# A change to a kernel

A Trainium2 kernel in raw Bass. Each change is traced through the code before it is run; then its result is given, and at the end why.

## The inputs

From the reference program:

~~~python
D_MODEL = 1024
BATCH = 1
SEQ = 256
DEPTH = 1
HEAD_DIM = 64
A_HEADS = 8
B_HEADS = 8
IDX_HEADS = 8
IDX_DIM = 64
DILATED_PATTERNS = ((128, 1), (512, 4), (2048, 16))
TOPK_MAX = 256
D_A = A_HEADS * HEAD_DIM
D_B = B_HEADS * HEAD_DIM
D_FF = ((8 * D_MODEL + 767) // 768) * 256
ROPE_THETA = 10000.0
RMS_EPS = 1e-6
BLOCK = 128
ATTN_SCALE = HEAD_DIM ** -0.5
IDX_SCALE = (IDX_DIM ** -0.5) * (IDX_HEADS ** -0.5)
IN_SPLITS = (D_A, D_A, D_A, D_B, HEAD_DIM, HEAD_DIM, IDX_HEADS * IDX_DIM, IDX_DIM, IDX_HEADS, D_MODEL, D_MODEL)
IN_OFFSETS = tuple(int(o) for o in np.cumsum(IN_SPLITS)[:-1])
D_IN = int(sum(IN_SPLITS))
MIX_WIDTH = D_MODEL
N_HEADS = (MIX_WIDTH // 2) // HEAD_DIM
N_KV_HEADS = 2
ATTN_WIDTH = N_HEADS * HEAD_DIM
KV_WIDTH = N_KV_HEADS * HEAD_DIM
CONV_CH = MIX_WIDTH - ATTN_WIDTH
CONV_GROUPS = CONV_CH // HEAD_DIM
CONV_W = 31
IN_WIDTH = ATTN_WIDTH + 2 * KV_WIDTH + 2 * CONV_CH
Q_BLOCK = 128
GRID_W = 64
ROPE_AXIS_DIM = HEAD_DIM // 2
def setup_inputs(seed=0):
    out = dict(first_inputs(seed))
    for name, value in second_inputs(seed + 1).items():
        if name != "x":
            out[name + "_2"] = value
    return out
def setup_inputs(seed=0):
    import zlib
    import numpy as np
    out = dict(_drawn_inputs(seed))
    spreads = {}
    factors = {'norm1_g_2': 3.384,
     'q_norm_g_2': 8.0,
     'k_norm_g_2': 8.0,
     'conv_b_2': 15.24,
     'conv_ln_g_2': 13.416,
     'conv_ln_b_2': 24.819,
     'norm2_g_2': 10.3,
     'final_g_2': 8.218}
    for name, (base, spread) in spreads.items():
        noise = np.random.default_rng([zlib.crc32(name.encode()), seed]).standard_normal(out[name].shape)
        drawn = base * np.exp(spread * noise) if base else spread * noise
        out[name] = __import__('jax').numpy.asarray(drawn.astype(out[name].dtype))
    for name, factor in factors.items():
        out[name] = (out[name] * factor).astype(out[name].dtype)
    return out
~~~

## The kernel

This version passes the check below. Parts that the changes do not touch are left out, as marked.

~~~python
from contextlib import ExitStack
import numpy as np
import concourse.bass as bass
from concourse import mybir
F32 = mybir.dt.float32
F32R = mybir.dt.float32r
U32 = mybir.dt.uint32
ALU = mybir.AluOpType
ACT = mybir.ActivationFunctionType
AX_X = mybir.AxisListType.X
P = 128
T = 256
TT = T // P
D = 1024
KD = D // P
HD = 64
NH = 8
FF = 2816
KF = FF // P
TOPK = 64
TAPS = 31
PAD = (TAPS - 1) // 2
POOL_TAPS = 16
# ... lines 24 to 35 left out
NNORM = 6
# ... lines 37 to 44 left out
GRANULES = (["qi0", "qi1", "small", "qb0", "qb1", "qa0", "qa1", "ka0", "ka1", "va0", "va1"]
# ... lines 46 to 53 left out
def slot_source(n):
    name = GRANULES[n]
    kind, i = name[:-1], name[-1:]
    if kind not in WIDE:
        return None
    i, first = int(i), n - int(i)
# ... lines 60 to 76 left out
C_ID, C_COS, C_SIN, C_ACOS, C_ASIN = 0, 128, 256, 384, 512
# ... lines 78 to 110 left out
class Psum:
# ... lines 112 to 114 left out
        self.at, self.order, self.uses, self.turn = {}, [], [0] * 8, dict.fromkeys(self.POOLS, 0)
        self.started = 0
    def plan(self, pool, name, bank=None):
        if bank is None:
            bank = self.POOLS[pool][self.turn[pool] % len(self.POOLS[pool])]
            self.turn[pool] += 1
        self.at[name] = (bank, self.uses[bank])
        self.order.append(name)
        self.uses[bank] += 1
    def bank(self, name):
        return self.banks[self.at[name][0]]
    def start(self, pe, name, freed=None):
        assert self.order[self.started] == name, (self.order[self.started], name)
        self.started += 1
        b, n = self.at[name]
        if freed:
            pe.wait_ge(*freed)
        elif n:
            pe.wait_ge(self.emptied[b], n)
        return self.banks[b]
    def fill(self, ins, name):
        ins.then_inc(self.filled[self.at[name][0]], 1)
    def full(self, eng, name):
        b, n = self.at[name]
        eng.wait_ge(self.filled[b], n + 1)
        return self.banks[b]
    def empty(self, ins, name, uses=1):
        ins.then_inc(self.emptied[self.at[name][0]], uses)
    def copied(self, eng, name):
        b, n = self.at[name]
        eng.wait_ge(self.emptied[b], n + 1)
def units(kind):
    return [(kind, t, j) for t in range(TT) for j in range(NH // 2)]
def pair_of(j):
    h = 4 * (j // 2) + j % 2
    return (h, h + 2)
IDX_UNITS = [(0, (0, 2, 4, 6)), (0, (1, 3, 5, 7))] + [(1, pair_of(j)) for j in range(NH // 2)]
SCORED_AHEAD = (("A", 0), ("A", 1), ("B", 0), ("B", 1), ("G", 0), ("G", 1))
PAIRED = "ABG"
GATE_STEPS = {"A": (0, 2, 4, 6, 8), "B": (1, 4, 8), "G": ()}
def gate_beside(kind, s):
    if s in GATE_STEPS[kind]:
        return GATE_STEPS[kind].index(s) + (len(GATE_STEPS["A"]) if kind == "B" else 0)
    return None
def scored_at(kind, s):
    if kind in PAIRED:
# ... lines 161 to 163 left out
    return [u for u in steps if u < len(units(kind)) and (kind, u) not in SCORED_AHEAD]
# ... lines 165 to 168 left out
    pieces = [(t, half) for half in range(2) for t in range(TT)]
    return sorted(pieces) if i == 2 else pieces
def nkeys(kind, t):
# ... lines 172 to 177 stand in the diff
    return ("match", h, t) if h < 2 else ("match", h)
def plan_psum(ps):
    def norm(i, banks=None):
# ... lines 181 to 183 left out
    def attention(kind):
        for s in range(len(units(kind)) + 2):
            for u in scored_at(kind, s):
                ps.plan("S", ("scores",) + units(kind)[u])
            if gate_beside(kind, s) is not None:
                ps.plan("D", ("gate", gate_beside(kind, s)))
            if (kind, s) == ("A", 0):
                for u in range(2):
# ... lines 192 to 211 stand in the diff
            ps.plan("D", (block, t))
    for t in range(TT):
        ps.plan("T", ("turn", "qi", t))
    ps.plan("T", ("turn", "k"))
    for t in range(TT):
        ps.plan("D", ("qa", t))
    for t in range(TT):
        ps.plan("T", ("turn", "qb", t))
    for n in range(2):
        ps.plan("S", ("index", n))
    for t in range(TT):
        ps.plan("D", ("ka", t))
    for n in range(2, 4):
        ps.plan("S", ("index", n))
    for t in range(TT):
        ps.plan("T", ("turn", "qa", t))
    for n in range(4, 6):
        ps.plan("S", ("index", n))
    for t in range(TT):
        ps.plan("D", ("va", t))
    for t in range(TT):
        ps.plan("T", ("turn", "ka", t))
    attention("A")
    attention("B")
# ... lines 236 to 243 left out
    for i, chunk in enumerate(chunks):
        ps.plan(None, chunk, bank=FF_BANKS[i % len(FF_BANKS)])
# ... lines 246 to 261 left out
    ps.plan("T", ("turn", "k2"))
    ps.plan("T", ("turn", "q2", 0))
    ps.plan("T", ("turn", "q2", 1))
    for u in range(2):
        ps.plan("S", ("scores",) + units("G")[u])
    attention("G")
    ps.plan(None, ("out2", 0, 0), bank=0)
    ps.plan(None, ("out2", 0, 1), bank=2)
# ... lines 270 to 276 stand in the diff
    ps.plan(None, ("norm", 3, 1, 0), bank=5)
    ps.plan(None, ("query", 1, 0), bank=2)
    ps.plan(None, ("norm", 3, 1, 1), bank=0)
# ... lines 280 to 283 left out
    ps.turn["D"] = 0
# ... lines 285 to 291 left out
def kernel_body(nc, x_in, stream, consts_in, params_in, norm_final, norm2_g, final_g,
                           peer_u, peer_v, out):
    with ExitStack() as ctx:
        def sb(name, shape, dt=F32):
            return ctx.enter_context(nc.sbuf_tensor(name, shape, dt))
        def sem(name):
            return ctx.enter_context(nc.semaphore(name))
        slab = sb("slab", [P, SLAB])
        base = slab_base(nc, slab)
        def at(name, col, shape, dt=F32):
            assert col + int(np.prod(shape[1:])) <= SLAB, name
            return nc.alloc_sbuf_tensor_at(name, shape, dt, offset=base + 4 * col)
# ... lines 304 to 336 left out
        w0 = x0 + 10 * D
        halves_of_late = {3: (w0 + D, w0 + 3 * D), 4: (x0 + 3 * D, w0 + 6 * D + 512)}
        half_query = {h: [at(f"raw_late{h}_{i}", col, [P, GRAIN // 2]) for i, col in enumerate(cols)] for h, cols in halves_of_late.items()}
        query_w = {h: raw[(NSPLIT + h) % RING] for h in range(RING)}
        query_w |= {5 + i: at(f"raw_late{5 + i}", col, [P, GRAIN]) for i, col in enumerate(late_cols)}
# ... lines 342 to 348 left out
        u_rows = [at(f"u_row{i}", col, [P, D]) for i, col in enumerate(u_cols)]
        v_rows = [at(f"v_row{i}", col, [P, D]) for i, col in enumerate(v_cols)]
        assert RING == 3 and len(set(u_cols + v_cols)) == 4 * BATCHES
        assert r0 + 2048 + 128 + 256 <= x0
        X = at("residual", x0, [P, TT, D])
# ... lines 354 to 359 left out
        yT_hi = at("yT_hi", x0 + 8 * D, [P, KD, T], F32R)
        hT_whole = at("hT_whole", x0 + 4 * D, [P, KD, T])
# ... lines 362 to 380 stand in the diff
        gain2 = sb("gain2", [P, D])
        tmp = gain2[:, :].rearrange("p (b n) -> p b n", b=2)
# ... lines 383 to 385 left out
        var = sb("var", [P, 2 * NNORM])
# ... lines 387 to 394 left out
        rden = sb("rden", [P, 3, TT, NH])
# ... lines 396 to 399 left out
        c0 = w0 + 5 * D + 2 * NKEY
# ... lines 401 to 420 left out
        def table(at, t, n=HD):
# ... lines 422 to 425 left out
        for b in range(6):
            banks.append(ctx.enter_context(nc.psum_tensor(f"bank{b}", [P, 512], F32)))
        hn_tile = ctx.enter_context(nc.psum_tensor("bank6_7", [P, 1024], F32))
        banks += [hn_tile[:, 0:512], hn_tile[:, 512:1024]]
        y_bank = banks[7]
        ps = Psum(banks, filled, emptied)
# ... lines 432 to 450 left out
        rotated_done = sem("rotated_done")
        relu_used = sem("relu_used")
# ... lines 453 to 459 stand in the diff
        high_done = sem("high_done")
        split_done = sem("split_done")
# ... lines 462 to 525 left out
        def _(sp):
            def load(n):
                r, source = n % RING, slot_source(n)
                if source is None:
                    sp.dma_start(raw[r][:, :], stream[n]).then_inc(weight_in[r], 16)
                    return
                first, half = source
                sp.dma_start(raw[r][:, :].rearrange("p (g n) -> p g n", g=2),
                             stream[first:first + 2, :, half * D:(half + 1) * D].rearrange("g p n -> p g n")).then_inc(weight_in[r], 16)
            sp.dma_start(X[:, 0, :], x_in[0:P, :]).then_inc(x_in_done[0], 16)
            sp.dma_start(consts[:, 0:P], consts_in[:, 0:P]).then_inc(ident_done, 16)
            sp.dma_start(X[:, 1, :], x_in[P:2 * P, :]).then_inc(x_in_done[1], 16)
            load(0)
            sp.dma_start(params[:, :], params_in).then_inc(consts_done, 16)
            load(1)
            sp.dma_start(consts[:, P:], consts_in[:, P:]).then_inc(tables_done, 16)
            load(2)
            def load_query(h):
                if h in half_query:
                    for half, home in enumerate(half_query[h]):
                        sp.dma_start(home[:, :], stream[NSPLIT + h, :, half * GRAIN // 2:(half + 1) * GRAIN // 2]).then_inc(late_weight_in[h - RING], 16)
                    return
                sp.dma_start(query_w[h][:, :], stream[NSPLIT + h]).then_inc(
                    weight_in[(NSPLIT + h) % RING] if h < RING else late_weight_in[h - RING], 16)
            for n in range(RING, NSPLIT):
                sp.wait_ge(split_done, n - RING + 1)
                load(n)
                if GRANULES[n] == "wp2":
                    ps.full(sp, ("conv", 3))
                    load_query(5)
                    load_query(4)
            for h in range(RING):
                sp.wait_ge(split_done, NSPLIT + h - RING + 1)
                load_query(h)
                if h == 0:
                    ps.full(sp, ("probs",) + units("G")[-1])
                    load_query(3)
            sp.wait_ge(conv_out, 2)
            for h in (6, 7):
                load_query(h)
            sp.wait_ge(last_in, 16)
            for half in range(2):
                cols = slice(half * 512, (half + 1) * 512)
                sp.wait_ge(fout_done, half + 1)
                sp.dma_start(out[0:P, cols], X[:, 0, cols]).then_inc(out_done, 16)
            for half in (1, 0):
                cols = slice(half * 512, (half + 1) * 512)
                sp.wait_ge(tile1_out if half == 0 else fout_done, 1 if half == 0 else 3)
                sp.dma_start(out[P:2 * P, cols], X[:, 1, cols]).then_inc(out_done, 16)
            sp.wait_ge(out_done, 2 * 16 * TT)
        @block.tensor
        def _(pe):
            mm = nc.tensor.matmul
            parts_read = [0]
            def mm3(out_ap, left, right, first, last, resumed=False):
                mm(out_ap, left[0], right[0], start=first, stop=False, skip_group_check=resumed)
                mm(out_ap, left[0], right[1], start=False, stop=False, skip_group_check=resumed)
                return mm(out_ap, left[1], right[0], start=False, stop=last, skip_group_check=resumed)
# ... lines 584 to 698 left out
            def pair_of_ff(name, j, fresh=None):
                w = granule(f"{name}{j}", KD)
                for chunks in halves_of(fresh):
                    for c in range(2):
                        bank = ps.start(pe, (name, j, c)) if chunks[0] == 0 else ps.bank((name, j, c))
                        for k in chunks:
                            high, low = cut(w, everything, k, slice(c * P, c * P + P))
                            mm(bank[:, :].rearrange("p (s t) -> p s t", s=2), high, hT_both[:, :, k, :], start=k == 0, stop=False,
                               skip_group_check=True)
# ... lines 708 to 710 left out
            def turn(source, name, n):
                bank = ps.start(pe, name)
                for c in range(n):
                    ins = nc.tensor.transpose(bank[:, c * P:(c + 1) * P], source(c), ident)
                ps.fill(ins, name)
# ... lines 716 to 729 left out
            def index_unit(n):
                t, heads = IDX_UNITS[n]
                nk = (t + 1) * P
                bank = ps.start(pe, ("index", n))
                for i, h in enumerate(heads):
                    rows = slice(HD * (h % 2), HD * (h % 2) + HD)
                    ins = mm(bank[:, i * nk:(i + 1) * nk], qT["qi"][rows, h // 2, t * P:(t + 1) * P],
                             kT[rows, 0, 0:nk], start=True, stop=True)
                ps.fill(ins, ("index", n))
            for t in range(TT):
                ps.copied(pe, ("turn", "qi", t))
            ps.copied(pe, ("turn", "k"))
            def index_pair(first):
                for n in range(first, first + 2):
# ... lines 744 to 750 left out
            def scores(kind, index, queries, key_of, s):
                _, t, j = units(kind)[s]
                nk = nkeys(kind, t) * P
                if kind == "G" and j == 0:
                    ps.copied(pe, ("turn", "q2", t))
                freed = (exp_done, 8 * index + s - 1) if kind == "G" and s >= 2 else None
                bank = ps.start(pe, ("scores",) + units(kind)[s], freed=freed)
                for i, h in enumerate(pair_of(j)):
                    rows = slice(HD * (h % 2), HD * (h % 2) + HD)
# ... lines 760 to 766 stand in the diff
                        scores(kind, index, queries, key_of, u)
                    f = gate_beside(kind, s)
                    if f is not None:
                        pair(f"gate{f}", ("gate", f), between=first_scores if s == 0 else None)
                    if kind == "G" and s == 8:
                        mean_of_conv(1)
                    if 1 <= s < 9:
                        _, t, j = todo[s - 1]
                        nb = nkeys(kind, t)
                        pe.wait_ge(exp_done, 8 * index + s)
# ... lines 777 to 806 stand in the diff
                    pe.wait_ge(conv_done, 1)
                else:
                    pe.wait_ge(parts_added, 1)
                    ps.copied(pe, ("taps",))
                for c in range(2 * half, 2 * half + 2):
                    ins = mm(ps.bank(("mean",))[:, 0:T], mean_w, conv_a[:, c, :], start=c == 0, stop=c == CC - 1)
                if half == 1:
                    ps.fill(ins, ("mean",))
            def var_of_conv(t):
                bank = ps.start(pe, ("var", t))
                pe.wait_ge(square_done, t + 1)
                for c in range(CC):
                    ins = mm(bank[:, 0:P], mean_w, conv_b[:, c, t * P:(t + 1) * P], start=c == 0, stop=c == CC - 1)
                ps.fill(ins, ("var", t))
            def taps(steps):
                for i in steps:
                    if i == 0:
                        pe.wait_ge(tap_diag_done, 1)
                        ps.copied(pe, ("conv", 3))
                        ps.start(pe, ("taps",))
                    ins = mm(ps.bank(("taps",))[:, 0:T], tap_diag[i], conv_in[:, 3, TAPS - PE_TAPS + i:TAPS - PE_TAPS + i + T],
# ... lines 828 to 836 stand in the diff
                    for t in range(TT):
                        ps.copied(pe, ("turn", name, t))
                for t in range(TT):
                    ps.copied(pe, ("va", t))
                for t in range(TT):
                    ps.copied(pe, ("turn", "qb", t))
                for u in range(2):
                    scores("A", 0, qT["qa"], keys_of_a, u)
            def first_scores_of_b():
# ... lines 846 to 852 stand in the diff
                bank = ps.start(pe, ("up", c))
                for i in range(2):
                    if c == 0:
                        for t in range(TT):
                            ps.copied(pe, ("y", "AB"[i], t))
                    part = [x[:, 4 * i:4 * i + 4, :] for x in w]
                    ins = channels(bank, i, part, (c % 2) * P, yT, range(4 * i, 4 * i + 4), 4 * i)
                ps.fill(ins, ("up", c))
            def merged_half(half):
                for c in range(4 * half, 4 * half + 4):
                    ps.copied(pe, ("up", c))
# ... lines 864 to 870 left out
            def down_part(j, t, half):
                w = parts_of(f"dn{j}", 2)
                bank = ps.start(pe, ("down", t, half)) if j == 0 else ps.bank(("down", t, half))
                for i in range(2):
                    k = 2 * j + i
                    ins = mm3(bank[:, :], cut((ff_hi, ff_lo), everything, k, slice(t * P, (t + 1) * P)),
                              cut(w, everything, i, slice(half * 512, (half + 1) * 512)), k == 0, k == KF - 1)
# ... lines 878 to 881 left out
            last = KF // 2 - 1
# ... lines 883 to 942 left out
            def out_products(q, t, *parts):
                n, first, last = GRANULES.index(f"wp{q}"), q // 2 == 0, q // 2 == 1
# ... lines 945 to 990 left out
            def query_of_head(h):
                w = query_weights(h)
                bank = ps.start(pe, ("query", h))
                for c in range(2):
                    for k in range(KD):
                        ins = mm(bank[:, c * T:(c + 1) * T], w(k, slice(c * P, (c + 1) * P)), hT_whole[:, k, :], start=k == 0, stop=k == KD - 1)
                ps.fill(ins, ("query", h))
            def score_tile(bank, h, t, at):
                for i in range(2):
                    ins = mm(bank[:, at + i * NKEY:at + (i + 1) * NKEY], query[:, h % 2, i, t * P:(t + 1) * P], keysT[:, i, :],
                             start=True, stop=True)
                return ins
            def tile_scores(h, t, freed=None):
                ps.copied(pe, ("query", h, t))
                ps.fill(score_tile(ps.start(pe, ("match", h, t), freed=freed), h, t, 0), ("match", h, t))
            def head_scores(h):
                ps.copied(pe, ("query", h))
# ... lines 1008 to 1010 left out
                ps.fill(ins, ("match", h))
            ps.copied(pe, ("y", "G", 0))
# ... lines 1013 to 1019 left out
            ps.fill(out_products(2, 0, "low tokens"), ("out2", 0, 0))
            high_tokens(3, 0)
# ... lines 1022 to 1028 stand in the diff
                ps.start(pe, ("out2", 1, q))
                done = high_tokens(q, 1)
                if q == 1:
                    done.then_inc(low_read, 1)
            ps.copied(pe, ("y", "G", 1))
# ... lines 1034 to 1036 left out
            for q in (2, 3):
# ... lines 1038 to 1040 left out
                ps.fill(out_products(q, 1, "low tokens"), ("out2", 1, q % 2))
# ... lines 1042 to 1095 left out
        def _(act):
# ... lines 1097 to 1112 left out
            def root_of_sums(n):
                activation(column(root, n), sumsq[:, 1, n:n + 1], ACT.Sqrt, scale=1.0 / D,
                           bias=column(var, n)).then_inc(root_done, 1)
# ... lines 1116 to 1134 left out
            def both_sums():
                warm(ACT.Sqrt)
                for t, half in halves_in_order("down"):
                    first, second = TT * 2 + t, TT * 3 + t
# ... lines 1139 to 1151 left out
                    if half == 0:
                        settle(activation(column(var, second), sumsq[:, 0, second:second + 1], ACT.Identity, scale=1.0 / D,
                                          bias=column(var, second)))
                    else:
                        root_of_sums(second)
                        root_of_sums(first)
            prepared = [0]
            def prepare(name, ahead=RING - 1):
                while prepared[0] <= min(GRANULES.index(name) + ahead, NSPLIT - 1):
                    n = prepared[0]
                    act.wait_ge(weight_in[n % RING], 16 * (n // RING + 1))
                    if parts_slot(n) == RING:
                        ps.full(act, ("taps",))
                        ps.full(act, ("scores",) + units("G")[-1])
                    elif n >= RING:
                        was_read(act, n - RING)
                    activation(w_hi[parts_slot(n)][:, :], raw[n % RING][:, :], ACT.Copy).then_inc(high_done, 1)
                    prepared[0] += 1
            def high_of_norm(i, halves=range(2)):
                for piece, (t, half) in enumerate(norm_pieces(i)):
                    if half not in halves or (i, t) == (2, 0):
                        continue
                    if i == 2 and (t, half) == (1, 0):
                        prepare("conv1", 0)
                    act.wait_ge(ht_full, 4 * i + piece + 1)
# ... lines 1177 to 1183 stand in the diff
                bank = ps.full(act, name)
                ps.empty(activation(out_ap, bank[:, :].rearrange("p (c t) -> p c t", c=4), ACT.Copy, scale=scale), name)
            def index_relu(n):
# ... lines 1187 to 1189 left out
                ps.empty(activation(relu[:, n % 2, :], bank[:, :], ACT.Relu), ("index", n))
            def attention(kind, index, base):
                todo = units(kind)
                for s in range(len(todo) + 1):
                    if s < len(todo):
                        _, t, j = todo[s]
                        nk = nkeys(kind, t) * P
                        act.wait_ge(max_done, 8 * index + s + 1)
                        if s >= 2:
                            ps.full(act, ("probs",) + todo[s - 2])
                        for i, h in enumerate(pair_of(j)):
                            source = ps.bank(("scores",) + todo[s]) if kind == "G" else S_sb[:, s % 2, :]
                            ins = activation(E_sb[:, s % 2, i * nk:(i + 1) * nk], source[:, i * nk:(i + 1) * nk], ACT.Exp,
                                             bias=negmax[:, index, t, h:h + 1],
                                             accum_out=den[:, index, t, h:h + 1])
# ... lines 1205 to 1215 stand in the diff
                    if f is not None:
                        prepare(f"gate{f}")
                        bank = ps.full(act, ("gate", f))
                        ps.empty(activation(gates[:, 2 * f:2 * f + 2, :], bank[:, :].rearrange("p (c t) -> p c t", c=2),
                                            ACT.Copy), ("gate", f))
                    if s >= 1:
# ... lines 1222 to 1236 stand in the diff
                        act.wait_ge(center_done, 1)
                    else:
                        ps.copied(act, ("mean",))
                    mine = slice(t * P, (t + 1) * P)
                    activation(conv_b[:, :, mine], conv_a[:, :, mine], ACT.Square).then_inc(square_done, 1)
            def sigmoid_of_gates(half):
                for f in (4, 5) if half == 0 else (6, 7):
                    ps.copied(act, ("gate", f))
# ... lines 1245 to 1251 left out
            for t in range(TT):
                copy_turned(("turn", "qi", t), qT["qi"][:, :, t * P:(t + 1) * P])
            name = ("turn", "k")
            ps.empty(activation(kT[:, :, :].rearrange("p w t -> p (w t)"), ps.full(act, name)[:, :], ACT.Copy), name)
            prepare("qa1")
            for t in range(TT):
                copy_turned(("turn", "qb", t), qT["qb"][:, :, t * P:(t + 1) * P])
# ... lines 1259 to 1278 left out
            for c in range(KD):
                act.wait_ge(merged_sum, c + 1)
                activation(merged_hi[:, c, :], ps.bank(("up", c))[:, 0:T], ACT.Copy).then_inc(merged_high, 1)
# ... lines 1282 to 1285 left out
            for t in range(TT):
                act.wait_ge(normed, 2 * TT + 3 * t + 1)
                activation(xs[:, t, 512:1024], X[:, t, 512:1024], ACT.Copy, scale=column(rstd, TT + t)).then_inc(normed_on_act, 1)
# ... lines 1289 to 1291 left out
            def high_of_ff(j):
                act.wait_ge(ff_full, j + 1)
                activation(ff_hi[:, 2 * j:2 * j + 2, :], full[:, j % 4, :].rearrange("p (c t) -> p c t", c=2),
                           ACT.Copy).then_inc(ff_high, 1)
# ... lines 1296 to 1311 left out
            def head_roots(n):
# ... lines 1313 to 1318 left out
                if n == 0:
                    act.wait_ge(final_rstd, 1)
                    activation(X[:, 0, :], hn[:, 0, :], ACT.Copy, scale=column(rstd, TT * 2)).then_inc(x_scaled, 1)
# ... lines 1322 to 1331 left out
            activation(X[:, 1, :], hn[:, 1, :], ACT.Copy, scale=column(rstd, TT * 2 + 1)).then_inc(x_scaled, 1)
# ... lines 1333 to 1340 left out
            name = ("turn", "k2")
            ps.empty(activation(kT[:, :, :].rearrange("p w t -> p (w t)"), ps.full(act, name)[:, :], ACT.Copy), name)
            for t in range(TT):
                copy_turned(("turn", "q2", t), qT["q2"][:, :, t * P:(t + 1) * P], SCALE)
# ... lines 1345 to 1347 left out
            attention("G", 2, 0)
            for t in range(TT):
                mine = slice(t * P, (t + 1) * P)
                ps.copied(act, ("var", t))
                activation(rstd_c[:, 1, mine], rstd_c[:, 0, mine], ACT.Sqrt).then_inc(lroot_done, 1)
            warm(ACT.Silu)
            for t in range(TT):
                mine = slice(t * P, (t + 1) * P)
                act.wait_ge(lnorm_done, t + 1)
                for c in range(CC):
                    ins = activation(conv_b[:, c, mine], conv_a[:, c, mine], ACT.Silu,
                                     bias=params[:, G_CONV + 2 * CC + c:G_CONV + 2 * CC + c + 1],
# ... lines 1360 to 1365 stand in the diff
                for half in range(2):
                    ps.copied(act, ("out2", t, half))
# ... lines 1368 to 1371 left out
            def copy_query_tile(h, t):
                bank = ps.full(act, ("query", h, t))
                ps.empty(activation(query[:, h, :, t * P:(t + 1) * P], bank[:, 0:2 * P].rearrange("p (w t) -> p w t", w=2), ACT.Copy),
                         ("query", h, t))
            def copy_match_tile(h, t):
                bank = ps.full(act, ("match", h, t))
                act.wait_ge(rstd_done, t + 1)
                activation(match[:, t * NH + h, :], bank[:, 0:2 * NKEY], ACT.Copy, scale=column(rstd, TT * 4 + t)).then_inc(match_done, 1)
            def copy_query(h):
                bank = ps.full(act, ("query", h))
                ps.full(act, ("match", h - 2) if h > 3 else ("match", h - 2, 1))
                ps.empty(activation(query[:, h % 2, :, :], bank[:, :].rearrange("p (w t) -> p w t", w=2), ACT.Copy), ("query", h))
            def copy_match(h):
                bank = ps.full(act, ("match", h))
                for t in range(TT):
                    ins = activation(match[:, t * NH + h, :], bank[:, t * 2 * NKEY:(t + 1) * 2 * NKEY], ACT.Copy,
                                     scale=column(rstd, TT * 4 + t))
                ins.then_inc(match_done, 1 if h < NH - 1 else 1 + TT * NH)
            def expert_exp_and_gelu(g, b, first=False):
                act.wait_ge(experts_ready, g + 1)
                activation(c_exp[:, b, :], c_top[:, b, :], ACT.Exp, bias=c_neg[:, b, :], scale=column(rstd, TT * 4) if first else 1.0,
# ... lines 1393 to 1415 left out
            for h in range(2, NH):
# ... lines 1417 to 1422 left out
                if h == 2:
                    act.wait_ge(gain2_done, 16)
                    activation(hn[:, 1, :], gain3, ACT.Copy).then_inc(gain_kept, 1)
# ... lines 1426 to 1451 left out
            activation(X[:, 1, 0:512], hn[:, 1, 0:512], ACT.Copy, scale=column(rstd, TT * 5 + 1)).then_inc(tile1_out, 1)
        @block.vector
        def _(dve):
# ... lines 1455 to 1474 left out
            def each(ap, n, width):
                return ap.unsqueeze(2).broadcast_to([P, n, width])
# ... lines 1477 to 1491 left out
            def gain_of_norm(i, half, t):
# ... lines 1493 to 1495 left out
                v.tensor_tensor(turned, turned, each(params[:, at:at + 4], 4, P), ALU.mult).then_inc(ht_full, 1)
# ... lines 1497 to 1553 left out
            def index_sum(n):
                t, heads = IDX_UNITS[n]
# ... lines 1556 to 1587 left out
            left = {c: list(range(first, TAPS - away)) for c, first, away in
# ... lines 1589 to 1611 left out
            def attention(kind, index, bias):
                todo = units(kind)
                for s in range(len(todo)):
# ... lines 1615 to 1622 stand in the diff
                        v.tensor_reduce(pair, bank[:, 0:2 * nk].rearrange("p (h n) -> p h n", h=2), AX_X, ALU.max,
                                        negate=True).then_inc(max_done, 1)
                    else:
# ... lines 1626 to 1630 left out
                        ps.empty(v.scalar_tensor_tensor(scaled, bank[:, 0:2 * nk].rearrange("p (h n) -> p h n", h=2), SCALE,
                                                        row(bias(t)[:, 0:nk], 2, nk), ALU.mult, ALU.add), name)
                        ps.copied(dve, name)
                        v.tensor_reduce(pair, scaled, AX_X, ALU.max, negate=True).then_inc(max_done, 1)
                    if kind == "A":
                        for _ in range(TOPK // 8 // (NH // 2)):
# ... lines 1637 to 1639 left out
                    if kind == "G":
                        if s == 7:
                            score_bank_read(todo[6])
                        conv_taps(6)
                        if s == 7:
                            conv_end()
# ... lines 1646 to 1658 stand in the diff
            def score_bank_read(unit):
                _, t, j = unit
                name = ("scores",) + unit
                dve.wait_ge(exp_done, 8 * 2 + 4 * t + j + 1)
                ps.empty(v.memset(flag[:, :], 0.0), name, NH // 2)
                ps.copied(dve, name)
            def conv_end():
# ... lines 1666 to 1670 left out
                ps.empty(v.tensor_tensor(conv_a[:, 3, :], conv_a[:, 3, :], bank[:, 0:T], ALU.add), ("taps",))
            def center_conv():
                bank = ps.full(dve, ("mean",))
                for t in range(TT):
                    mine = slice(t * P, (t + 1) * P)
# ... lines 1676 to 1678 left out
                    else:
                        ps.empty(ins, ("mean",))
            def low_of_y(kind, index, t):
                base = 4 if kind == "B" else 0
                where = (slice(None), slice(base, base + 4), slice(t * P, (t + 1) * P))
# ... lines 1684 to 1698 stand in the diff
                dve.wait_ge(merged_high, c + 1)
                ps.empty(v.tensor_tensor(merged_lo[:, c, :], ps.bank(("up", c))[:, 0:T], merged_hi[:, c, :].bitcast(F32),
                                         ALU.subtract), ("up", c))
# ... lines 1702 to 1749 left out
            for t in range(TT):
                for w in range(2):
# ... lines 1752 to 1754 left out
                    last = v.tensor_tensor(four(turn_tab[:, t, 2 * w + 1, :]), four(table(C_ASIN, t)),
# ... lines 1756 to 1767 left out
            def down_part(t, half):
                residual("down", parts=[(t, half)],
                         then=lambda t, cols: v.tensor_tensor(hn[:, t, cols], X[:, t, cols], gain2[:, cols], ALU.mult).then_inc(gained, 1))
# ... lines 1771 to 1848 left out
            attention("G", 2, None)
            for t in range(TT):
                bank = ps.full(dve, ("var", t))
                ps.empty(v.tensor_scalar(rstd_c[:, 0, t * P:(t + 1) * P], bank[:, 0:P], EPS, None, ALU.add), ("var", t))
            def layer_norm(t):
                mine = slice(t * P, (t + 1) * P)
                dve.wait_ge(lroot_done, t + 1)
                settle(v.reciprocal(rstd_c[:, 0, mine], rstd_c[:, 1, mine]))
                if t:
                    ps.copied(dve, ("mean",))
                v.tensor_tensor(conv_a[:, :, mine], conv_a[:, :, mine], row(rstd_c[:, 0, mine], CC, P), ALU.mult).then_inc(lnorm_done, 1)
            def low_of_conv(t):
                mine = slice(t * P, (t + 1) * P)
                dve.wait_ge(conv_high, t + 1)
# ... lines 1863 to 1871 stand in the diff
                at = G_NORM + 8 * 3 + 4 * half
                ps.empty(v.tensor_tensor(hT_whole[:, 4 * half:4 * half + 4, t * P:(t + 1) * P],
                                         bank[:, :].rearrange("p (c t) -> p c t", c=4), each(params[:, at:at + 4], 4, P), ALU.mult), name)
# ... lines 1875 to 1883 left out
            first_scores = ps.bank(("match", 0, 0))
            lists = [(first_scores[:, w * NKEY:(w + 1) * NKEY], s_top[:, w, :], s_work[:, 1, w, :], s_idx[:, 0, w, :]) for w in range(2)]
# ... lines 1886 to 2127 left out
        def _(pool):
# ... lines 2129 to 2143 left out
            before = GRANULES.index("wp0") + 1
# ... lines 2145 to 2155 left out
            for tap in range(TAPS - POOL_TAPS, TAPS):
                first = tap == TAPS - POOL_TAPS
# ... lines 2158 to 2171 left out
            def gather(table_in, rows, arrived, b, m, last=None, pair=(0, 1)):
                named = expert if table_in is peer_u else expert_v
                for i in pair:
                    nc.gpsimd.indirect_dma_start(
                        rows[2 * m + i][:, :], None, table_in,
                        bass.IndirectOffsetOnAxis(ap=named[:, b, 2 * m + i:2 * m + i + 1], axis=0)).then_inc(arrived[m] if i == 0 or last is None else last, 16)
# ... lines 2178 to 2258 left out
def kernel(**inputs):
# ... lines 2260 to 2264 left out
    qa, ka, va, qb, kb, vb, qi, ki, wi, ga, gb = [w_in[:, ofs[i]:ofs[i + 1]] for i in range(11)]
# ... lines 2266 to 2285 left out
    cols = lambda x: x.reshape(-1, P).T
# ... lines 2287 to 2305 left out
~~~

## The check

Each version is built for the chip and then run in the instruction-level simulator with its race detector on. The run must end, and the outputs must be finite and agree with the reference within bounds. A version can fail by a data race, a semaphore race, a deadlock, NaN or inf, wrong values, a read of memory that it has not written, or a refusal by the build. The simulator fills memory that was never written with NaN and refuses most reads of bytes that still belong to an earlier tile. The race detector takes semaphore waits and drains, with what follows from them, as order. Queue order serves between TensorE's matmuls and transposes, except in the row-tile case below; on another engine it does not order a compute instruction's write after an earlier compute instruction's read, whatever the distance. It also counts as data races, when nothing orders them, two engines on one PSUM bank and 32-partition quadrant, reads included; two matmuls from different row tiles of one tiling mode into one bank and quadrant; and two Pool instructions in which different Q7 cores both read or both write the same 16 partitions, the cores being counted from each operand's start partition. A wait on an engine's compute instruction covers its earlier compute instructions. Most reads of SBUF or PSUM bytes last written under another tensor's name are refused, padding included.

## Change 1, to the kernel above

~~~diff
--- before.py
+++ after.py
@@ -172,6 +172,8 @@
     return TT if kind == "G" else t + 1
 def scored_after(h):
     return [h - 1] + ([h] if h == NH - 1 else [])
+VALUES_AT = {3: 0, 5: 2, 8: 4, 9: 6}
+FACTOR_AT = {6: 0, 9: 1}
 def turned_back(h, t=None):
     return ("query", h, t) if h < 2 else ("query", h)
 def scores_of(h, t=None):
@@ -192,20 +194,20 @@
                     ps.plan("S", ("scores",) + units(kind)[u])
             if 1 <= s < 9:
                 ps.plan("T", ("probs",) + units(kind)[s - 1])
-            if s == 7:
-                ps.plan("T", ("y", kind, 0))
+            if s in FACTOR_AT:
+                ps.plan("T", ("factor", kind, FACTOR_AT[s]))
+            if s in (3, 8):
+                ps.plan(None, ("y", kind, s // 8), bank=7)
             if kind == "G" and s == 0:
                 ps.plan(None, ("taps",), bank=1)
             if kind == "G" and s == 7:
                 ps.plan(None, ("mean",), bank=3)
-        if kind == "G":
-            for t in range(TT):
-                ps.plan(None, ("var", t), bank=3 + t)
-        else:
-            if kind == "A":
-                for u in range(2):
-                    ps.plan("S", ("scores",) + units("B")[u])
-            ps.plan("T", ("y", kind, 1))
+            if kind == "G" and s == 8:
+                for t in range(TT):
+                    ps.plan(None, ("var", t), bank=3 + t)
+        if kind == "A":
+            for u in range(2):
+                ps.plan("S", ("scores",) + units("B")[u])
     norm(0)
     for block in ("qi", "small", "qb"):
         for t in range(TT):
@@ -270,7 +272,6 @@
     ps.plan(None, ("norm", 3, 0, 0), bank=5)
     ps.plan(None, ("query", 0, 0), bank=0)
     ps.plan(None, ("norm", 3, 0, 1), bank=3)
-    ps.plan(None, ("y", "G", 1), bank=6)
     ps.plan(None, ("match", 0, 0), bank=3)
     ps.plan(None, ("out2", 1, 1), bank=4)
     ps.plan(None, ("out2", 1, 0), bank=1)
@@ -362,19 +363,20 @@
         hn = at("hn", x0 + 8 * D, [P, TT, D])
         S_sb = at("S_sb", w0, [P, 2, 512])
         E_sb = at("E_sb", w0 + D, [P, 2, 512])
-        PT = at("PT", w0 + 2 * D, [P, 2, 512])
+        PT = at("PT", w0 + 2 * D, [P, 4, 512])
         merged_lo = at("merged_lo", w0, [P, KD, T], F32R)
         relu = at("relu", w0 + 3 * D, [P, 2, 512])
         score = at("score", w0 + 4 * D, [P, TT, T])
         selected = at("selected", w0 + 4 * D + 512, [P, TT, T])
         conv_p = at("conv_p", w0 + 4 * D, [P, T])
         conv_m = at("conv_m", w0 + 4 * D + T, [P, T])
-        y_tok = at("y_tok", w0 + 5 * D, [P, 512])
+        rden_wide = at("rden_wide", w0 + 5 * D, [P, NH, HD])
         ff_lo = at("ff_lo", w0, [P, KF, T], F32R)
         match = at("match", w0, [P, TT * NH + 1, 2 * NKEY])
         query = at("query", w0 + 4 * D + 2 * NKEY, [P, 2, 2, T])
         assert w0 + 5 * D + 512 + 2 * D <= SLAB
         full = at("full", w0 + 5 * D + 512, [P, 4, 512])
+        rden_rows = full[:, 3, :]
         hot = full[:, 0, :].rearrange("p (w a b) -> p w a b", w=2, b=ETOP)
         consts = sb("consts", [P, NCONST])
         params = sb("params", [P, NPARAM])
@@ -453,7 +455,8 @@
         max_done = sem("max_done")
         exp_done = sem("exp_done")
         pv_done = sem("pv_done")
-        y_emptied = sem("y_emptied")
+        factor_done = sem("softmax_factors_done")
+        y_scaled = sem("y_scaled")
         gate_done = sem("gate_done")
         part_read = sem("part_read")
         low_read = sem("low_out_weights_read")
@@ -760,7 +763,7 @@
                     ins = mm(bank[:, i * nk:(i + 1) * nk], queries[rows, h // 2, t * P:(t + 1) * P],
                              key_of(h)[rows, 0:nk], start=True, stop=True)
                 ps.fill(ins, ("scores",) + units(kind)[s])
-            def attention(kind, index, queries, key_of, value_of, in_front_of_last_turn=None, first_scores=None):
+            def attention(kind, index, queries, key_of, value_of, then=None, first_scores=None):
                 todo = units(kind)
                 for s in range(len(todo) + 2):
                     for u in scored_at(kind, s):
@@ -777,30 +780,40 @@
                         turn(lambda c: E_sb[:, (s - 1) % 2, c * P:(c + 1) * P], ("probs",) + todo[s - 1], 2 * nb)
                     if kind == "G" and s == 7:
                         taps(range(sum(TAPS_AT[:s]), PE_TAPS))
-                    if s == 7:
-                        turn_y(kind, index, 0)
                     if kind == "G" and s == 9:
                         for t in range(TT):
                             var_of_conv(t)
-                    if s >= 2:
-                        _, t, j = todo[s - 2]
-                        nb = nkeys(kind, t)
-                        ps.copied(pe, ("probs",) + todo[s - 2])
-                        if j == 0 and 2 * index + t:
-                            pe.wait_ge(y_emptied, 2 * index + t)
-                        for i, h in enumerate(pair_of(j)):
-                            for kb in range(nb):
-                                ins = mm(y_bank[:, h * HD:(h + 1) * HD], PT[:, (s - 2) % 2, (i * nb + kb) * P:(i * nb + kb + 1) * P],
-                                         value_of(kb, h), start=kb == 0, stop=kb == nb - 1)
-                        ins.then_inc(pv_done, 1)
+                    if s in FACTOR_AT:
+                        turn_factors(kind, index, FACTOR_AT[s])
+                    if s in VALUES_AT:
+                        weighted_values(kind, VALUES_AT[s], value_of)
                     if kind == "G" and s < len(TAPS_AT) - 1:
                         taps(range(sum(TAPS_AT[:s]), sum(TAPS_AT[:s + 1])))
                     if kind == "G" and s == 7:
                         mean_of_conv(0)
-                if kind != "G":
-                    if in_front_of_last_turn:
-                        in_front_of_last_turn()
-                    turn_y(kind, index, 1)
+                if then:
+                    then()
+            def weighted_values(kind, first, value_of):
+                _, t, j = units(kind)[first]
+                nb = nkeys(kind, t)
+                bank = ps.bank(("y", kind, t)) if j else ps.start(pe, ("y", kind, t))
+                for u in (first, first + 1):
+                    ps.copied(pe, ("probs",) + units(kind)[u])
+                for heads in ((0,), (1,)) if kind == "A" else ((0, 1),):
+                    cols = slice((j + heads[0]) * P, (j + heads[-1] + 1) * P)
+                    for kb in range(nb):
+                        for odd in range(2):
+                            probs = PT[:, (first + odd) % 4, 0:2 * nb * P].rearrange("p (i b n) -> p i b n", i=2, b=nb)
+                            ins = mm(bank[odd * HD:(odd + 1) * HD, cols].rearrange("p (i n) -> p i n", i=len(heads)),
+                                     value_of(kb, pair_of(j + odd)[heads[0]]), probs[:, heads[0]:heads[-1] + 1, kb, :],
+                                     start=kb == 0, stop=kb == nb - 1, skip_group_check=True)
+                if j:
+                    ps.fill(ins, ("y", kind, t))
+                else:
+                    ins.then_inc(pv_done, 1)
+            def turn_factors(kind, index, t):
+                pe.wait_ge(factor_done, 2 * index + t + 1)
+                turn(lambda c: rden_wide[:, 2 * c:2 * c + 2, :].rearrange("p h n -> p (h n)"), ("factor", kind, t), 4)
             def mean_of_conv(half):
                 if half == 0:
                     ps.start(pe, ("mean",))
@@ -828,9 +841,6 @@
                              start=i == 0, stop=i == PE_TAPS - 1)
                     if i == PE_TAPS - 1:
                         ps.fill(ins, ("taps",))
-            def turn_y(kind, index, t):
-                pe.wait_ge(y_emptied, 2 * index + t + 1)
-                turn(lambda c: y_tok[:, c * P:(c + 1) * P], ("y", kind, t), 4)
             keys_of_a = lambda h: qT["ka"][:, h // 2, :]
             def first_scores_of_a():
                 for name in ("qa", "ka"):
@@ -846,7 +856,7 @@
                 for u in range(2):
                     scores("B", 1, qT["qb"], lambda h: kT[:, 1, :], u)
             attention("A", 0, qT["qa"], keys_of_a, lambda kb, h: va[:, kb, h * HD:(h + 1) * HD], first_scores=first_scores_of_a,
-                      in_front_of_last_turn=first_scores_of_b)
+                      then=first_scores_of_b)
             attention("B", 1, qT["qb"], lambda h: kT[:, 1, :], lambda kb, h: vb[:, kb, :])
             for c in range(KD):
                 w = granule(f"up{c // 2}", KD)
@@ -1022,7 +1032,6 @@
             turn_of_out(0, 0)
             ps.fill(out_products(3, 0, "low tokens"), ("out2", 0, 1))
             query_of_tile(0, 0, fresh=True, between=lambda: turn_of_out(0, 1))
-            turn_y("G", 2, 1)
             tile_scores(0, 0)
             pe.wait_ge(y_high, 2 * 2 + 2)
             for q in (1, 0):
@@ -1177,7 +1186,8 @@
                     activation(hT_hi[:, 4 * half:4 * half + 4, t * P:(t + 1) * P],
                                ps.bank(("norm", i, t, half))[:, :].rearrange("p (c t) -> p c t", c=4), ACT.Copy).then_inc(ht_high, 1)
             def high_of_y(kind, base, t):
-                bank = ps.full(act, ("y", kind, t))
+                bank = ps.bank(("y", kind, t))
+                act.wait_ge(y_scaled, 2 * "ABG".index(kind) + t + 1)
                 activation(yT_hi[:, base:base + 4, t * P:(t + 1) * P], bank[:, :].rearrange("p (c t) -> p c t", c=4),
                            ACT.Copy).then_inc(y_high, 1)
             def copy_turned(name, out_ap, scale=1.0):
@@ -1205,11 +1215,11 @@
                         ins.then_inc(exp_done, 1)
                     if (kind, s) == ("B", 0):
                         high_of_y("A", 0, 1)
+                    if s == 7:
+                        high_of_y(kind, base, 0)
                     if s == 8:
                         if kind == "G":
                             warm(ACT.Sqrt)
-                        high_of_y(kind, base, 0)
-                        if kind == "G":
                             prepare("wp3", 0)
                             squares_of_conv()
                     f = gate_beside(kind, s)
@@ -1222,15 +1232,30 @@
                         name = ("probs",) + todo[s - 1]
                         n = 2 * nkeys(kind, todo[s - 1][1]) * P
                         bank = ps.full(act, name)
-                        if s >= 3:
-                            act.wait_ge(pv_done, 8 * index + s - 2)
-                        ps.empty(activation(PT[:, (s - 1) % 2, 0:n], bank[:, 0:n], ACT.Copy), name)
+                        if index or s > 4:
+                            probs_used(8 * index + s - 1 - 4)
+                        ps.empty(activation(PT[:, (s - 1) % 4, 0:n], bank[:, 0:n], ACT.Copy), name)
+                    if s == 6 or (s == 8 and kind != "G"):
+                        copy_factor(kind, s // 8)
                     if kind == "G" and s in (1, 2):
                         prepare(f"wp{s}", 0)
                 if kind == "B":
                     prepare("gate7", RING)
                 if kind == "B":
                     high_of_y(kind, base, 1)
+            def probs_used(unit):
+                kind, t, last = "ABG"[unit // 8], unit // 4 % 2, unit // 2 % 2
+                if last:
+                    ps.full(act, ("y", kind, t))
+                else:
+                    act.wait_ge(pv_done, 2 * (unit // 8) + t + 1)
+            def copy_factor(kind, t):
+                name = ("factor", kind, t)
+                bank = ps.full(act, name)
+                before = 2 * "ABG".index(kind) + t
+                if before:
+                    act.wait_ge(y_scaled, before)
+                ps.empty(activation(rden_rows, bank[:, :], ACT.Copy), name)
             def squares_of_conv():
                 for t in range(TT):
                     if t == 0:
@@ -1360,6 +1385,8 @@
                                      scale=params[:, G_CONV + CC + c:G_CONV + CC + c + 1])
                 settle(ins)
                 activation(yT_hi[:, CC:2 * CC, mine], conv_b[:, :, mine], ACT.Copy).then_inc(conv_high, 1)
+                if t == 0:
+                    copy_factor("G", 1)
             act.dma_start(gain3, norm2_g).then_inc(gain2_done, 16)
             def sums_of_tile(t):
                 n = TT * 4 + t
@@ -1615,8 +1642,8 @@
                     _, t, j = todo[s]
                     nk = nkeys(kind, t) * P
                     name = ("scores",) + todo[s]
-                    if s == 6 and kind != "A":
-                        normalise(kind, index, 0)
+                    if s == 5:
+                        factors_of(kind, index, 0)
                     bank = ps.full(dve, name)
                     pair = negmax[:, index, t, pair_of(j)[0]:pair_of(j)[1] + 1:2]
                     if kind == "G":
@@ -1646,13 +1673,14 @@
                             score_bank_read(todo[7])
                     if (kind, s) == ("B", 0):
                         low_of_y("A", 0, 1)
-                    if s == 6 and kind == "A":
+                    if s == 6:
                         normalise(kind, index, 0)
                     if s == 7:
                         low_of_y(kind, index, 0)
                 if kind == "G":
                     center_conv()
-                else:
+                factors_of(kind, index, 1)
+                if kind != "G":
                     normalise(kind, index, 1)
                     if kind == "B":
                         low_of_y(kind, index, 1)
@@ -1684,15 +1712,14 @@
                 dve.wait_ge(y_high, 2 * index + t + 1)
                 ps.empty(v.tensor_tensor(yT_lo[where], ps.bank(("y", kind, t))[:, :].rearrange("p (c t) -> p c t", c=4),
                                          yT_hi[where].bitcast(F32), ALU.subtract), ("y", kind, t))
-            def normalise(kind, index, t):
+            def factors_of(kind, index, t):
                 dve.wait_ge(exp_done, 8 * index + 4 * t + 4)
                 settle(v.reciprocal(rden[:, index, t, :], den[:, index, t, :]))
-                dve.wait_ge(pv_done, 8 * index + 4 * t + 4)
-                if index or t:
-                    before = ("y", kind, 0) if t else ("y", "ABG"[index - 1], 1)
-                    ps.full(dve, before)
-                v.tensor_tensor(y_tok[:, :].rearrange("p (h n) -> p h n", h=NH), y_bank[:, :].rearrange("p (h n) -> p h n", h=NH),
-                                each(rden[:, index, t, :], NH, HD), ALU.mult).then_inc(y_emptied, 1)
+                v.tensor_copy(rden_wide[:, :, :], each(rden[:, index, t, :], NH, HD)).then_inc(factor_done, 1)
+            def normalise(kind, index, t):
+                ps.copied(dve, ("factor", kind, t))
+                y = ps.full(dve, ("y", kind, t))
+                v.tensor_tensor(y[:, :], y[:, :], rden_rows, ALU.mult).then_inc(y_scaled, 1)
             attention("A", 0, lambda t: table(C_LOGC, t, T))
             attention("B", 1, lambda t: selected[:, t, :])
             def low_of_merged(c):
@@ -1863,9 +1890,9 @@
                 v.tensor_tensor(yT_lo[:, CC:2 * CC, mine], conv_b[:, :, mine], yT_hi[:, CC:2 * CC, mine].bitcast(F32),
                                 ALU.subtract).then_inc(conv_out, 1)
             layer_norm(0)
-            normalise("G", 2, 1)
             layer_norm(1)
             low_of_conv(0)
+            normalise("G", 2, 1)
             def turned_gain(t, half):
                 name = ("norm", 3, t, half)
                 bank = ps.full(dve, name)
~~~

### Trace

1. Hunks in diff order.
 - `VALUES_AT`, `FACTOR_AT`: step tables.
 - `plan_psum`: the T-pool "y" turns become "factor" at s=6 and s=9. ("y",kind,t) is planned on bank 7 at s=3 and s=8. G's "var" moves inside the loop, and ("y","G",1) on bank 6 goes.
 - Buffers: `PT` grows from [P,2,512] to [P,4,512] at w0+2D. `y_tok` becomes `rden_wide` at w0+5D. `rden_rows = full[:, 3, :]` is new.
 - Semaphores: `y_emptied` goes; `factor_done` and `y_scaled` arrive; `pv_done` now counts one per (kind, t).
 - PE: `weighted_values` makes y transposed directly; `turn_factors` transposes the reciprocals; `turn_y` goes.
 - ACT: `high_of_y` waits on `y_scaled`; `probs_used` and `copy_factor` are new.
 - DVE: `factors_of` and `normalise` are split, and `normalise("G",2,1)` moves after `low_of_conv(0)`.

2. Plan against PE start order, kind G.
 - s=3: plan probs 2, y0; PE turns probs 2, then `weighted_values(…,0)` starts y0.
 - s=6: probs 5, then factor 0 in both.
 - s=7: probs 6, then mean; `taps` starts nothing there.
 - s=8: plan probs 7, y1, var 0, var 1; PE starts probs 7 and y1, and then var at the head of s=9.
 - s=9: factor 1 in both. The assertion in `start` holds.

3. Does the swapped product place heads rightly? For j=0, `pair_of(0)`=(0,2) and `pair_of(1)`=(1,3). odd=0 writes partitions 0–63, chunk 0 for head 0 and chunk 1 for head 2; odd=1 writes 64–127 for heads 1 and 3. For j=2 the columns are chunks 2 and 3, with heads 4 to 7. `PT` holds chunk i*nb+kb, which is what "p (i b n)" unpacks. Layout agrees.

4. Accumulation bits. The first matmul of odd=0 clears bits in quadrants 0–1, that of odd=1 in quadrants 2–3. By the Trainium skill's PSUM page, groups in different quadrants of a bank are independent. In A, heads (0,) finish all kb before heads (1,) start; clearing removes bits, not data. The odd tiles are column tiles with K=128, so no row tiles meet.

5. Can the factor chain stall, index 0? DVE s=5 `factors_of` waits exp_done 4. PE s=6 turns factor 0 on factor_done 1. ACT s=6 copies it. DVE s=6, after posting max_done 7, runs `normalise`, waiting on factor 0 copied and y0 full; y0 was filled by PE at s=5 (first=2). ACT s=7 does `high_of_y` on y_scaled 1, DVE s=7 does `low_of_y` and empties bank 7, and PE s=8 starts y1. Each wait points at work already issued ahead. No cycle here.

6. `probs_used` at index 0, s=5: unit 0, last=0, waits pv_done 1, incremented by PE at s=3. s=7: unit 2, last=1, waits y0 full, from s=5. Slot (s-1)%4 is then free. At index 1, s=1, unit 4 gives pv_done 2, and at s=3 unit 6 gives y1 of A full. Sound for reuse of `PT` by `PT`.

7. Operands. `normalise` reads y from PSUM and `rden_rows` from SBUF, so one PSUM input; it writes fp32. Legal.

8. Who else owns the bytes `PT` has gained? The old end was w0+3D; the new end is w0+4D. Slots 2 and 3 lie at w0+3D to w0+4D. `relu` covers the same range, but index work precedes attention in the plan; its DVE calls are left out. Another owner is printed: `halves_of_late = {3: (w0 + D, w0 + 3 * D), ...}`, each tile [P, GRAIN//2]. A raw slot is viewed as two halves of D columns, so GRAIN is 2048 and `raw_late3_1` is w0+3D to w0+4D exactly: `PT` slots 2 and 3.

9. When is that half loaded? SP after load_query(0): `ps.full(sp, ("probs",) + units("G")[-1])`, then `load_query(3)`. That wait says PE has transposed probs unit 7 out of `E_sb`. It covers the first half at w0+D. At that moment ACT still has to write `PT[:, 3, …]`, at G s=8 and released by the very same fill, and PE still reads slots 2 and 3 in `weighted_values("G", 6, …)` at s=9. SP waits on neither. The earlier split_done wait concerns granules up to NSPLIT-3 and cannot be the closer as printed; the probs fill is the wait aimed at attention's buffers. With two slots `PT` ended at w0+3D, so the wait sufficed before. The DMA write is unordered with ACT's write and PE's reads.

10. `rden_rows` gets the same question. `full` starts at w0+5D+512, and row 3 adds 1536: columns w0+7D to w0+7D+512. `halves_of_late` entry 4 has its second half at w0+6D+512, 1024 wide, ending at w0+7D+512. So `raw_late4_1` contains all of `rden_rows`.

11. Its load: after wp2 is issued, `ps.full(sp, ("conv", 3))`, `load_query(5)`, `load_query(4)`. PE `taps` at i=0 waits on conv 3 being copied, so this load belongs around the beginning of G attention, with completion only on `late_weight_in`. ACT's `copy_factor("G", 0)` at s=6 waits on the factor fill and `y_scaled`; neither implies that DMA has landed. The ACT write to `full[:, 3, :]` and DVE's read in `normalise` are unordered with the DMA. If the DMA lands first, the factors overwrite head 4's query weights, later read under another name; if it lands after, `normalise` reads weights.

12. Kinds A and B use `rden_rows` before FF fills `full`, and the printed lines show no load there at that time, so the trouble begins in G.

13. Forecast: two overlaps, both with DMA writes that no wait orders against attention's new buffers. The one met first is `rden_rows` against `raw_late4_1` at G s=6, then `PT` slots 2 and 3 against `raw_late3_1` at G s=8 and s=9. Refused reads or wrong query scores could follow, but the missing order is there on every schedule. A data race is expected.

Verdict before the run: it fails with a data race (chance of passing: 5 in 100).

### Result

The version failed with a data race.

~~~text
RaceCondition: Single-core race (core 0)
WRITE(full_139) without proper synchronization with prior op WRITE(raw_late4_1_82) that updates late_weight_in4 to 32, but this WRITE only waited on late_weight_in4 >= 0. The prior op is SDMA packets on HWDGE queue of SP (qSPDynamicHW) engines 0,1,2,3,4,5,6,7,8,9,10,11,12,13,14,15 (#77 on engine 0).
Prior Instruction I-294 :  SP DMACopy out=[dt.float32@raw_late4_1_82_set:[[1024, 128], [1, 1024]]] in=[dt.float32@stream_dram_set+19661824:[[2048, 128], [1, 1024]]] queue=qSPDynamicHW mode=Copy oob_is_err=True cce_op=AluOpType.bypass single_packet=False ant_dge_precooked=True  update:S[late_weight_in4]+=16
Current Instruction I-4534 : ACT Activation wait:S[y_scaled]>=4 out=[dt.float32@full_139_set+1536:[[2048, 128], [1, 512]]] in=[dt.float32@bank5_set:[[512, 128], [1, 512]], 0, 1, 0] func=ActivationFunctionType.Copy  update:S[emptied_bank5]++1
~~~

## Trying a fix

Steps 10 and 11 found it: I-4534, `copy_factor("G", 0)`, writes `full_139_set+1536`, inside `raw_late4_1`, filled by I-294 (`late_weight_in4`). Step 9's `raw_late3_1` has the same slip. SP must issue each load after the attention buffer's last reader: `y_scaled` 6, and the fill of ("y", "G", 1).

~~~diff
--- before.py
+++ after.py
@@ -557,13 +557,13 @@
                     ps.full(sp, ("conv", 3))
                     load_query(5)
-                    load_query(4)
             for h in range(RING):
                 sp.wait_ge(split_done, NSPLIT + h - RING + 1)
                 load_query(h)
                 if h == 0:
-                    ps.full(sp, ("probs",) + units("G")[-1])
+                    ps.full(sp, ("y", "G", 1))
                     load_query(3)
             sp.wait_ge(conv_out, 2)
-            for h in (6, 7):
+            sp.wait_ge(y_scaled, 6)
+            for h in (4, 6, 7):
                 load_query(h)
             sp.wait_ge(last_in, 16)
~~~

The sixth `y_scaled` follows the last read of `rden_rows`. The fill of ("y", "G", 1) follows the last read of `PT` and covers the earlier probs turn out of `E_sb`. Semaphore counts and space stay the same. A deadlock would need the last G values or factors to depend on a query load, and no printed line shows that. The left-out lines around the second G tile may still hide another fault. Chance of passing: 80 in 100.

The patched version passed the check.

The run confirms that the patched version passes; it was not run on a chip. The patch cures both overlaps and gives up the early prefetch of head 4's weights. No run tested the `PT` hunk alone. That no other wait needs the later loads was a guess at left-out lines. Another place to mend is the home of `rden_rows` in G: `S_sb` is unused in G's printed lines, though untested as that home.

## Why change 1 failed

The deciding rule is in the Trainium skill's DMA page: only the full completion count shows that a DMA's data has landed. An engine that writes the same bytes can be ordered after that count and after the last read of the loaded data, or the DMA can be issued after the buffer's last reader and last writer. A wait for the count alone would end the race reported here, but the factors would still overwrite query weights that are read later.

Before the change the printed attention code did not touch row 3 of `full`, and `PT` ended at w0 + 3D, where `raw_late3_1` begins.

A chip would be harmed: factors and query weights can overwrite each other.

The trace in hindsight. The forecast was right, and steps 10 and 11 decided it. Step 8 inferred GRAIN = 2048; the message's row step of 2048 confirms it. Step 8 also let the `relu` overlap go on plan order, with its DVE calls left out; the patched version keeps that overlap and passes. Step 11's placing of the load near the start of G attention rested partly on left-out lines. The second fault, of steps 8 and 9, is not in the patched version, whose load waits for `("y", "G", 1)`. No run showed that race by itself.

To carry over. When a change adds a buffer or enlarges one in a hand-placed slab, compute its column range and compare it with every other buffer, prefetch homes included. Then check for each overlapping DMA that it is ordered after the buffer's last reader and last writer, or that the buffer's first writer is ordered after the DMA's full count and after the last read of its data.
